# A change to a kernel

A Trainium2 kernel in Tile. Each change is traced through the code before it is run; then its result is given, and at the end why.

## The reference

~~~python
import math
import jax
import jax.numpy as jnp
from jax import lax
import numpy as np
D_MODEL = 1024
BATCH = 1
SEQ = 1024
DEPTH = 1
CHUNK = 64
Q_BLOCK = 128
ATT_HEADS = 8
HEAD_DIM = 64
ATT_WIDTH = ATT_HEADS * HEAD_DIM
LRU_WIDTH = D_MODEL - ATT_WIDTH
LRU_BLOCKS = 8
LRU_BLOCK_DIM = LRU_WIDTH // LRU_BLOCKS
CONV_WIDTH = 4
LRU_C = 8.0
D_FF = -(-8 * D_MODEL // (3 * 256)) * 256
IN_WIDTH = 3 * ATT_WIDTH + ATT_HEADS + 2 * LRU_WIDTH
NORM_EPS = 1e-6
kernel_name = "hymba_fox_rglru_swiglu_layer"
def rmsnorm(x, g):
    xf = x.astype(jnp.float32)
    y = xf * lax.rsqrt(jnp.mean(xf * xf, axis=-1, keepdims=True) + NORM_EPS)
    return (y * g.astype(jnp.float32)).astype(x.dtype)
def forgetting_attention(q, k, v, cum_logf):
    seq = q.shape[2]
    scale = 1.0 / math.sqrt(HEAD_DIM)
    outs = []
    for start in range(0, seq, Q_BLOCK):
        end = start + Q_BLOCK
        qb = q[:, :, start:end]
        kb = k[:, :, :end]
        vb = v[:, :, :end]
        s = jnp.einsum('bhqd,bhkd->bhqk', qb, kb).astype(jnp.float32) * scale
        s = s + (cum_logf[:, :, start:end, None] - cum_logf[:, :, None, :end])
        mask = jnp.arange(start, end)[:, None] >= jnp.arange(end)[None, :]
        s = jnp.where(mask[None, None], s, -jnp.inf)
        p = jax.nn.softmax(s, axis=-1).astype(vb.dtype)
        outs.append(jnp.einsum('bhqk,bhkd->bhqd', p, vb))
    return jnp.concatenate(outs, axis=2)
def causal_depthwise_conv(x, w, b):
    seq = x.shape[1]
    xp = jnp.pad(x, ((0, 0), (CONV_WIDTH - 1, 0), (0, 0)))
    y = b
    for j in range(CONV_WIDTH):
        y = y + xp[:, j:j + seq] * w[j]
    return y
def _lin_combine(c1, c2):
    a1, b1 = c1
    a2, b2 = c2
    return a1 * a2, a2 * b1 + b2
def rg_lru(x, w_a, b_a, w_x, b_x, lam):
    bsz, seq, ch = x.shape
    xb = x.reshape(bsz, seq, LRU_BLOCKS, LRU_BLOCK_DIM)
    gate_a = jnp.einsum('bsnd,nde->bsne', xb, w_a).reshape(bsz, seq, ch) + b_a
    gate_x = jnp.einsum('bsnd,nde->bsne', xb, w_x).reshape(bsz, seq, ch) + b_x
    r = jax.nn.sigmoid(gate_a.astype(jnp.float32))
    i = jax.nn.sigmoid(gate_x.astype(jnp.float32))
    log_a = -LRU_C * r * jax.nn.softplus(-lam.astype(jnp.float32))
    a = jnp.exp(log_a)
    u = jnp.sqrt(-jnp.expm1(2.0 * log_a)) * (i * x.astype(jnp.float32))
    _, h = lax.associative_scan(_lin_combine, (a, u), axis=1)
    return h.astype(x.dtype)
def setup_inputs(seed: int = 0) -> dict:
    key = jax.random.key(seed)
    ks = jax.random.split(key, 20)
    f32 = jnp.float32
    nrm = lambda k, shape, s: jax.random.normal(k, shape, f32) * s
    x = jax.random.normal(ks[0], (BATCH, SEQ, D_MODEL), f32)
    norm1_g = 1.0 + nrm(ks[1], (DEPTH, D_MODEL), 0.02)
    w_in = nrm(ks[2], (DEPTH, D_MODEL, IN_WIDTH), D_MODEL ** -0.5)
    q_norm_g = 1.0 + nrm(ks[3], (DEPTH, HEAD_DIM), 0.02)
    k_norm_g = 1.0 + nrm(ks[4], (DEPTH, HEAD_DIM), 0.02)
    b_f = 2.0 + nrm(ks[5], (DEPTH, ATT_HEADS), 0.5)
    conv_w = nrm(ks[6], (DEPTH, CONV_WIDTH, LRU_WIDTH), CONV_WIDTH ** -0.5)
    conv_b = nrm(ks[7], (DEPTH, LRU_WIDTH), 0.01)
    w_a = nrm(ks[8], (DEPTH, LRU_BLOCKS, LRU_BLOCK_DIM, LRU_BLOCK_DIM), LRU_BLOCK_DIM ** -0.5)
    b_a = nrm(ks[9], (DEPTH, LRU_WIDTH), 0.01)
    w_x = nrm(ks[10], (DEPTH, LRU_BLOCKS, LRU_BLOCK_DIM, LRU_BLOCK_DIM), LRU_BLOCK_DIM ** -0.5)
    b_x = nrm(ks[11], (DEPTH, LRU_WIDTH), 0.01)
    ac = jax.random.uniform(ks[12], (DEPTH, LRU_WIDTH), f32, 0.9, 0.999)
    a0 = ac ** (1.0 / LRU_C)
    lam = jnp.log(a0) - jnp.log1p(-a0)
    attn_out_g = 1.0 + nrm(ks[13], (DEPTH, ATT_WIDTH), 0.02)
    lru_out_g = 1.0 + nrm(ks[14], (DEPTH, LRU_WIDTH), 0.02)
    w_out = nrm(ks[15], (DEPTH, D_MODEL, D_MODEL), D_MODEL ** -0.5)
    norm2_g = 1.0 + nrm(ks[16], (DEPTH, D_MODEL), 0.02)
    w_gate = nrm(ks[17], (DEPTH, D_MODEL, D_FF), D_MODEL ** -0.5)
    w_up = nrm(ks[18], (DEPTH, D_MODEL, D_FF), D_MODEL ** -0.5)
    w_down = nrm(ks[19], (DEPTH, D_FF, D_MODEL), D_FF ** -0.5)
    return {"x": x, "norm1_g": norm1_g, "w_in": w_in, "q_norm_g": q_norm_g,
            "k_norm_g": k_norm_g, "b_f": b_f, "conv_w": conv_w, "conv_b": conv_b,
            "w_a": w_a, "b_a": b_a, "w_x": w_x, "b_x": b_x, "lam": lam,
            "attn_out_g": attn_out_g, "lru_out_g": lru_out_g, "w_out": w_out,
            "norm2_g": norm2_g, "w_gate": w_gate, "w_up": w_up, "w_down": w_down}
def reference(x, norm1_g, w_in, q_norm_g, k_norm_g, b_f, conv_w, conv_b, w_a, b_a,
              w_x, b_x, lam, attn_out_g, lru_out_g, w_out, norm2_g, w_gate, w_up,
              w_down):
    bsz, seq, _ = x.shape
    split_at = [ATT_WIDTH, 2 * ATT_WIDTH, 3 * ATT_WIDTH, 3 * ATT_WIDTH + ATT_HEADS,
                3 * ATT_WIDTH + ATT_HEADS + LRU_WIDTH]
    for l in range(DEPTH):
        h = rmsnorm(x, norm1_g[l])
        proj = h @ w_in[l]
        q, k, v, f_logit, lru_x, lru_gate = jnp.split(proj, split_at, axis=-1)
        q = rmsnorm(q.reshape(bsz, seq, ATT_HEADS, HEAD_DIM), q_norm_g[l])
        k = rmsnorm(k.reshape(bsz, seq, ATT_HEADS, HEAD_DIM), k_norm_g[l])
        v = v.reshape(bsz, seq, ATT_HEADS, HEAD_DIM)
        q, k, v = (t.transpose(0, 2, 1, 3) for t in (q, k, v))
        log_f = jax.nn.log_sigmoid(f_logit.astype(jnp.float32) + b_f[l].astype(jnp.float32))
        cum_logf = jnp.cumsum(log_f, axis=1).transpose(0, 2, 1)
        att = forgetting_attention(q, k, v, cum_logf)
        att = att.transpose(0, 2, 1, 3).reshape(bsz, seq, ATT_WIDTH)
        xc = causal_depthwise_conv(lru_x, conv_w[l], conv_b[l])
        hr = rg_lru(xc, w_a[l], b_a[l], w_x[l], b_x[l], lam[l])
        rec = hr * jax.nn.gelu(lru_gate)
        mixed = jnp.concatenate([rmsnorm(att, attn_out_g[l]), rmsnorm(rec, lru_out_g[l])], axis=-1)
        x = x + mixed @ w_out[l]
        h2 = rmsnorm(x, norm2_g[l])
        x = x + (jax.nn.silu(h2 @ w_gate[l]) * (h2 @ w_up[l])) @ w_down[l]
    return x
_drawn_inputs = setup_inputs
def setup_inputs(seed=0):
    import zlib
    import numpy as np
    out = dict(_drawn_inputs(seed))
    spreads = {}
    factors = {'q_norm_g': 5.483,
     'k_norm_g': 6.994,
     'b_a': 21.635,
     'b_x': 8.0,
     'attn_out_g': 58.458,
     'lru_out_g': 66.734,
     'norm2_g': 14.359}
    for name, (base, spread) in spreads.items():
        noise = np.random.default_rng([zlib.crc32(name.encode()), seed]).standard_normal(out[name].shape)
        drawn = base * np.exp(spread * noise) if base else spread * noise
        out[name] = jnp.asarray(drawn.astype(out[name].dtype))
    for name, factor in factors.items():
        out[name] = (out[name] * factor).astype(out[name].dtype)
    return out
~~~

## The kernel

This version passes the check below. Parts that the changes do not touch are left out, as marked.

~~~python
import math
from contextlib import ExitStack
import concourse.bass as bass
import concourse.tile as tile
from concourse import mybir
from concourse.masks import make_identity
from concourse._compat import with_exitstack
F32 = mybir.dt.float32
F32R = mybir.dt.float32r
BF16 = mybir.dt.bfloat16
I32 = mybir.dt.int32
AF = mybir.ActivationFunctionType
ALU = mybir.AluOpType
AX = mybir.AxisListType
PSUM = bass.MemoryType.PSUM
DRAM = bass.MemoryType.DRAM
P = 128
S = 1024
D = 1024
H = 8
HD = 64
AW = 512
FF = 2816
NB = S // P
KC = D // P
NFT = FF // P
EPS = 1e-6
NEG = -1e30
@with_exitstack
def hymba_layer(ctx: ExitStack, tc: tile.TileContext, x, norm1_g, w_in, q_norm_g, k_norm_g, b_f,
# ... lines 31 to 33 left out
    act, dve, pool, pe, sp = nc.scalar, nc.vector, nc.gpsimd, nc.tensor, nc.sync
    def f32(ap):
        return ap.bitcast(F32)
    cp = ctx.enter_context(tc.tile_pool(name="cp", bufs=1))
    sl = ctx.enter_context(tc.tile_pool(name="sl", bufs=1))
    dr = ctx.enter_context(tc.tile_pool(name="dr", bufs=1, space=DRAM))
    psp = ctx.enter_context(tc.tile_pool(name="psp", bufs=1, space=PSUM))
    def slot(tag, name, dt=F32, shape=(P, 1024)):
        return sl.tile(list(shape), dt, tag=tag, name=name)
    def big(tag, name, shape=(P, 4, 1024)):
        return sl.tile(list(shape), F32R, tag=tag, name=name)
    BANKS = {"st": 3, "o": 2, "mx": 2, "tr": 1}
    A4, B4 = ("st", "st", "st", "tr"), ("o", "o", "mx", "mx")
    def bank(tag, name):
        return psp.tile([P, 512], F32, tag=tag, name=name, bufs=BANKS[tag])
    cyc = [0]
    def any_bank(name, tags=("st", "st", "st", "o", "o", "mx")):
        cyc[0] += 1
        return bank(tags[cyc[0] % len(tags)], name)
    def split(src, h, l, gain=None):
        if gain is None:
            act.copy(out=h, in_=src)
            dve.tensor_sub(out=l, in0=src, in1=f32(h))
        else:
            act.activation(out=h, in_=src, func=AF.Copy, scale=gain)
            dve.scalar_tensor_tensor(out=l, in0=src, scalar=gain, in1=f32(h), op0=ALU.mult, op1=ALU.subtract)
    def rstd(out_t, ss, n, neghalf):
        dve.tensor_scalar(out=out_t, in0=ss, scalar1=1.0 / n, scalar2=EPS, op0=ALU.mult, op1=ALU.add)
        pool.tensor_tensor(out=out_t, in0=out_t, in1=neghalf, op=ALU.pow)
    def rstd_newton(y, ss, n, w):
        v, t = nt[:, 0, :w], nt[:, 1, :w]
        dve.tensor_scalar(out=v, in0=ss, scalar1=1.0 / n, scalar2=EPS, op0=ALU.mult, op1=ALU.add)
        dve.tensor_scalar(out=t.bitcast(I32), in0=v.bitcast(I32), scalar1=1, scalar2=None, op0=ALU.logical_shift_right)
        dve.tensor_scalar(out=y.bitcast(I32), in0=t.bitcast(I32), scalar1=-1, scalar2=0x5F3759DF, op0=ALU.mult, op1=ALU.add)
        for _ in range(3):
            dve.tensor_mul(out=t, in0=y, in1=y)
            dve.scalar_tensor_tensor(out=t, in0=t, scalar=-0.5, in1=v, op0=ALU.mult, op1=ALU.mult)
            dve.scalar_tensor_tensor(out=y, in0=t, scalar=1.5, in1=y, op0=ALU.add, op1=ALU.mult)
    def hs(half):
        return slice(half * 512, (half + 1) * 512)
    xt = [None] * NB
    def load_x(b):
        xt[b] = slot(("q%d" % b) if b < 4 else ("k%d" % (b - 4)), f"xt{b}")
        sp.dma_start(out=xt[b], in_=x[0, b * P:(b + 1) * P, :])
    grow = slot("r3", "grow")
    sp.dma_start(out=grow[0:1, :], in_=norm1_g[0:1, :])
    load_x(0)
    load_x(1)
    ones1 = cp.tile([P, P], F32, name="ones1")
# ... lines 83 to 87 left out
    neghalf = cp.tile([P, 64], F32, name="neghalf")
    pool.memset(neghalf, -0.5)
    ident = cp.tile([P, P], F32, name="ident")
    make_identity(nc, ident)
    identb = cp.tile([P, P], BF16, name="identb")
    mq = cp.tile([P, P], BF16, name="mq")
    mk = cp.tile([P, 2 * P], BF16, name="mk")
    NV = 42
    vrow = slot("q3", "vrow", F32, (NV, P))
    vcol = cp.tile([P, NV], F32, name="vcol")
    bft = cp.tile([P, H], F32, name="bft")
    nlc = cp.tile([P, 4], F32, name="nlc")
    rsR = cp.tile([P, NB], F32, name="rsR")
    rsA = cp.tile([P, NB], F32, name="rsA")
    ss1 = cp.tile([P, NB], F32, name="ss1")
    rs1 = cp.tile([P, NB], F32, name="rs1")
    ss2 = cp.tile([P, NB], F32, name="ss2")
    rs2 = cp.tile([P, NB], F32, name="rs2")
    fz = cp.tile([P, H, NB], F32, name="fz")
    Ag, Lg, CW, CB, BA, BX, LM, QG, KG = 0, 4, 8, 24, 28, 32, 36, 40, 41
    def col(i):
        return vcol[:, i:i + 1]
    fd = dr.tile([2, H, S], F32, name="fd")
    rd = dr.tile([H, S], F32, name="rd")
    x1d = dr.tile([S, D], F32, name="x1d")
    def small_constants():
# ... lines 114 to 118 left out
        for r0, n, src in ((Ag, 4, attn_out_g), (Lg, 4, lru_out_g), (CB, 4, conv_b), (BA, 4, b_a), (BX, 4, b_x), (LM, 4, lam)):
            sp.dma_start(out=vrow[r0:r0 + n, :], in_=src[0].rearrange("(t p) -> t p", p=P))
        sp.dma_start(out=vrow[CW:CW + 16, :], in_=conv_w[0].rearrange("j (t p) -> (j t) p", p=P))
        for r0, src in ((QG, q_norm_g), (KG, k_norm_g)):
            for o in range(2):
                sp.dma_start(out=vrow[r0:r0 + 1, o * HD:(o + 1) * HD], in_=src[0:1, :])
        sp.dma_start(out=bft, in_=b_f[0:1, :].broadcast_to([P, H]))
# ... lines 126 to 130 left out
        e4 = cp.tile([P, 4], F32, name="e4")
        d4 = cp.tile([P, 4], F32, name="d4")
        p4 = cp.tile([P, 4], F32, name="p4")
# ... lines 134 to 142 left out
    s2t = cp.tile([P, 64], F32, name="s2t")
    nt = cp.tile([P, 2, 16], F32, name="nt")
    def atanh(p_t, z, n):
        s2 = s2t[:, :n]
        dve.tensor_mul(out=s2, in0=z, in1=z)
        dve.tensor_scalar(out=p_t, in0=s2, scalar1=1.0 / 17, scalar2=None, op0=ALU.mult)
        for c in (15, 13, 11, 9, 7, 5, 3):
            dve.scalar_tensor_tensor(out=p_t, in0=p_t, scalar=1.0 / c, in1=s2, op0=ALU.add, op1=ALU.mult)
        dve.scalar_tensor_tensor(out=p_t, in0=p_t, scalar=1.0, in1=z, op0=ALU.add, op1=ALU.mult)
    def transposed_split(xn, b, dst):
        for kg in range(2):
            ps = any_bank(f"tp{b}_{kg}")
            for j in range(4):
                kc = kg * 4 + j
                pe.transpose(ps[:, j * P:(j + 1) * P], xn[:, kc * P:(kc + 1) * P], ident)
            h, l = dst(b, kg)
            split(ps.rearrange("p (k t) -> p k t", k=4), h, l)
# ... lines 160 to 176 left out
        def dst(b, kg):
            if b < 4:
                return hA[:, kg * 4:kg * 4 + 4, ts], hB[kg][:, :, ts]
            return hC[:, kg * 4:kg * 4 + 4, ts], hD[kg][:, :, ts]
        transposed_split(xn, b, dst)
    VW = 65
    KA, QA, KB, QB = range(4)
    sets = [None, None]
    QM = [None, None]
# ... lines 186 to 189 left out
    def prep(p):
        c, cc = p // 2, (p % 2) * P
        for nm, src, g, th, tl in (("k", kn, KG, "x0", "x1"), ("q", qn, QG, "x2", "x3")):
            h = slot(th, f"{nm}h{p}", F32R)
            l = slot(tl, f"{nm}l{p}", F32R)
            for half in range(2):
                ps = bank("st" if p == 0 and half else "tr", f"tr{p}{nm}{half}")
                for b in range(4):
                    pe.transpose(ps[:, b * P:(b + 1) * P], src[c][half][:, b, cc:cc + P], ident)
                split(ps, h[:, hs(half)], l[:, hs(half)], gain=col(g))
            stage[nm + "h"], stage[nm + "l"] = h, l
    kbs = [None] * 3
    def load_max(h):
        p, o = h // 2, h % 2
        rows = slice(o * HD, (o + 1) * HD)
        for dst, src in ((QM[o][:HD, :], "qh"), (kbs[h % 3][:HD, :], "kh")):
            sp.dma_start(out=f32(dst), in_=f32(stage[src][rows, :]))
        sp.dma_start(out=f32(kbs[h % 3][65:67, :]), in_=fd[:, h, :])
    def load_rest(h):
        o, s = h % 2, sets[h % 2]
        rows = slice(o * HD, (o + 1) * HD)
        for dst, src in ((s[:HD, QA, :], "qh"), (s[:HD, KA, :], "kh"), (s[:HD, QB, :], "ql"), (s[HD:, KA, :], "kl"),
                         (s[HD:, QA, :], "qh")):
            sp.dma_start(out=f32(dst), in_=f32(stage[src][rows, :]))
    def max_steps(h):
        s, qm, kb = sets[h % 2], QM[h % 2], kbs[h % 3]
        nm = cp.tile([P, 16], F32, tag="nm", name=f"nm{h}", bufs=2)
        steps = []
        def mk_step(qb):
            def step():
                n = qb + 1
                for ch, (j0, j1) in enumerate([(0, min(n, 4))] + ([(4, n)] if n > 4 else [])):
                    nk = (j1 - j0) * P
                    ps = bank("mx", f"mx{h}_{qb}_{ch}")
                    w = max(nk, 256)
                    diag = j1 == n
                    pe.matmul(ps[:, :w], qm[:67, qb * P:(qb + 1) * P], kb[:67, j0 * P:j0 * P + w], start=True, stop=not diag)
                    if diag:
                        pe.matmul(ps[:, nk - P:nk], identb, mq, start=False, stop=True)
                    dve.tensor_reduce(out=nm[:, ch * 8 + qb:ch * 8 + qb + 1], in_=ps[:, :nk], axis=AX.X, op=ALU.max, negate=True)
            return step
        def rows(half):
            def step():
                if half:
                    dve.tensor_tensor(out=nm[:, 4:8], in0=nm[:, 4:8], in1=nm[:, 12:16], op=ALU.min)
                ps = bank("mx", f"mt{h}{half}")
                pe.transpose(ps[:4, :P], nm[:, 4 * half:4 * half + 4], ident)
                mr = cp.tile([4, P], F32R, tag="mr", name=f"mr{h}{half}", bufs=4)
                act.copy(out=mr, in_=ps[:4, :P])
                sp.dma_start(out=f32(s[64:65, QB, hs(half)]), in_=f32(mr))
            return step
# ... lines 241 to 245 left out
    def sumsq_to_rstd(sq, dst, n, ps, b0=0, b1=NB):
        for b in range(b0, b1):
            pe.matmul(ps[:, b:b + 1], sq[:, b * P:(b + 1) * P], ones1[:, 0:1], start=True, stop=True)
        rstd_newton(dst[:, b0:b1], ps[:, b0:b1], n, b1 - b0)
    with tc.tile_pool(name="pp", bufs=1) as pp:
        CH = {"g0": (2056, 256), "g1": (2312, 256), "x0": (1544, 256), "x1": (1800, 256), "k0": (512, 256), "k1": (768, 256),
              "q0": (0, 256), "q1": (256, 256), "v0": (1024, 256), "v1": (1280, 256)}
        ORDER = ["g0", "g1", "x0", "x1", "v0", "v1", "k0", "k1", "q0", "q1"]
        W = {}
        def load_w(c):
            c0, n = CH[c]
            q = []
            for kk in range(4):
# ... lines 259 to 262 left out
                else:
                    raw = pp.tile([P, 2, 264], F32, tag="wr", name=f"wr{c}_{kk}", bufs=3)
# ... lines 265 to 272 left out
                else:
                    h = pp.tile([P, 2, 264], F32R, tag="wh", name=f"wh{c}_{kk}", bufs=6)
                    l = pp.tile([P, 2, 264], F32R, tag="wl", name=f"wl{c}_{kk}", bufs=6)
# ... lines 276 to 279 left out
        def next_w(c):
            i = ORDER.index(c) + 1
            if i < len(ORDER):
                load_w(ORDER[i])
# ... lines 284 to 320 left out
        G = [slot("s%d" % t, f"G{t}") for t in range(4)]
        def evac_g(c):
            def f(ps, t2, ts):
                act.activation(out=G[2 * c + t2][:, ts], in_=ps, func=AF.Gelu_apprx_tanh)
            return f
# ... lines 326 to 337 left out
        for g, src in ((0, w_a), (1, w_x)):
# ... lines 339 to 342 left out
        sqR = cp.tile([P, S], F32, tag="sqacc", name="sqR")
# ... lines 344 to 346 left out
        def evac_x(c):
            def f(ps, t2, ts):
                act.copy(out=xr[2 * c + t2][:, ts], in_=ps)
            return f
        xcs = {}
        def lru_conv(t):
            xc = slot(("x0", "k0", "x0", "k2")[t], f"xc{t}")
            act.activation(out=xc, in_=xr[t], func=AF.Identity, scale=col(CW + 12 + t), bias=col(CB + t))
            for d in (1, 2, 3):
                dve.scalar_tensor_tensor(out=xc[:, d:], in0=xr[t][:, :S - d], scalar=col(CW + 4 * (3 - d) + t), in1=xc[:, d:], op0=ALU.mult, op1=ALU.add)
            xs = [slot(tag, f"xs{t}{half}", F32R, (P, 2, 512)) for half, tag in enumerate(("x1", "r%d" % t))]
            for half in range(2):
                split(xc[:, hs(half)], xs[half][:, 0], xs[half][:, 1])
            xcs[t] = xc, xs
# ... lines 361 to 365 left out
            def piece(half, g, dst, bias):
                def f():
                    ps = bank(("tr", "mx")[g], f"lg{t}{half}{g}")
                    for m, (a, v) in enumerate(((wgh, 0), (wgh, 1), (wgl, 0))):
                        pe.matmul(ps, a[:, g, t, :], xss[half][:, v], start=(m == 0), stop=(m == 2))
                    act.activation(out=dst[:, hs(half)], in_=ps, func=AF.Sigmoid, bias=col(bias + t))
                return f
            return [piece(half, g, dst, bias) for half in range(2) for g, (dst, bias) in enumerate(((r, BA), (i, BX)))]
        def lru(t):
            xc, xss, r, i = xcs[t]
            e = pp.tile([P, S], F32, tag="sq", name=f"e{t}")
# ... lines 377 to 397 left out
        n2lc = cp.tile([P, 4], F32, name="n2lc")
        dve.tensor_scalar(out=n2lc, in0=nlc, scalar1=-2.0, scalar2=None, op0=ALU.mult)
        lnhalf = cp.tile([P, 1], F32, name="lnhalf")
        pool.memset(lnhalf, -math.log(2.0))
        def evac_v(c):
            def f(ps, b):
                act.copy(out=vn[c][b // 4][:, b % 4, :], in_=ps[:, :256])
            return f
        def evac_qk(c, dst, nm):
            def f(ps, b):
# ... lines 408 to 410 left out
                if b % 4 == 3:
                    o = dst[c][b // 4].rearrange("p b (h d) -> p (b h) d", d=HD)
                    if (nm, c, b) == ("q", 1, 7):
                        sq = cp.tile([P, 16, HD], F32, tag="sqacc", name="sqlast")
                    else:
                        sq = pp.tile([P, 16, HD], F32, tag="sq", name=f"sq{nm}{c}{b}")
                    act.activation(out=sq, in_=o, func=AF.Square)
                    rs = cp.tile([P, 16], F32, tag="rs", name=f"rs{nm}{c}{b}", bufs=2)
# ... lines 419 to 422 left out
        def alloc(dst, c, tag):
            for half in range(2):
                dst[c][half] = slot("%s%d" % (tag, 2 * c + half), f"{tag}n{c}{half}", F32, (P, 4, 256))
        def proj_vkq(c, dst, evac, n=256, mid=None, hooks=(), late=None):
            next_w(c)
            alloc(dst, int(c[1]), c[0])
# ... lines 429 to 442 left out
        def log_f():
            dve.tensor_add(out=fz, in0=fz, in1=bft.unsqueeze(2).broadcast_to([P, H, NB]))
            z = fz.rearrange("p h b -> p (h b)")
            ft_ = cp.tile([P, 64], F32, name="ft_")
            fe = cp.tile([P, 64], F32, name="fe")
            fp = cp.tile([P, 64], F32, name="fp")
# ... lines 449 to 485 left out
        def lru_mid(t):
            def f():
                if t < 3:
                    lru_conv(t + 1)
                lru(t)
            return f
# ... lines 492 to 494 left out
        def f1():
            fes[0] = log_f()
# ... lines 497 to 499 left out
        def first_head():
            sets[0] = big("hA", "set0")
            qms = big("hB", "qms", (P, 2, 1024))
            QM[0], QM[1] = qms[:, 0, :], qms[:, 1, :]
            for n in (KB, QB):
                pool.memset(f32(sets[0][64:67, n, :]), 1.0)
            pool.memset(f32(qms[64:67, 0:2, :]), 1.0)
            pool.memset(f32(qms[64:65, 0:2, :]), 0.0)
            kbs[0] = sets[0][:, KB, :]
            load_max(0)
            load_rest(0)
# ... lines 511 to 522 left out
    az = az_stack.enter_context(tc.tile_pool(name="az", bufs=1))
    kb2 = az.tile([P, S], F32R, name="kb2")
# ... lines 525 to 527 left out
    for i in range(2):
        vh = az.tile([P, NB + 1, VW], F32R, name=f"vh{i}")
        vl = az.tile([P, NB + 1, VW], F32R, name=f"vl{i}")
# ... lines 531 to 534 left out
    sqA = cp.tile([P, S], F32, tag="sqacc", name="sqA")
    def vprep(h):
        c, cc = h // 4, (h % 4) * HD
        vh, vl = vsets[h % 2]
        for half in range(2):
            src = vn[c][half][:, :, cc:cc + HD]
            h_, l_ = vh[:, half * 4:half * 4 + 4, :HD], vl[:, half * 4:half * 4 + 4, :HD]
            act.copy(out=h_, in_=src)
            pool.tensor_sub(out=l_, in0=src, in1=f32(h_))
# ... lines 544 to 546 left out
    def att_steps(h):
# ... lines 548 to 553 left out
        def mk_step(half, j):
            jmax = 4 * half + 3
            def scores():
# ... lines 557 to 561 left out
                N = 512 - off
# ... lines 563 to 568 left out
                pt = az.tile([P, 512], F32, tag="pt", name=f"pt{h}_{half}_{j}", bufs=3)
# ... lines 570 to 579 left out
            def pv():
# ... lines 581 to 586 left out
                if j == jmax:
                    if o == 0 and half == 0:
                        attr[p] = az.tile([P, S], F32, tag="attr", name=f"attr{p}")
                        dqs[p] = cp.tile([P, 4, 4], F32, tag="dq", name=f"dq{p}", bufs=2)
                    oe = az.tile([VW, 512], F32, tag="oe", name=f"oe{h}{half}", bufs=2)
# ... lines 592 to 599 left out
    def finish_pair(p):
        rb = spread(p, (0, 1))
        a = attr[p]
        atth[p] = slot("q%d" % p, f"atth{p}", F32R)
        attl[p] = slot("k%d" % p, f"attl{p}", F32R)
        pool.tensor_mul(out=a, in0=a, in1=rb)
        split(a, atth[p], attl[p], gain=col(Ag + p))
        if p == 0:
            act.activation(out=sqA, in_=a, func=AF.Square)
        else:
            act.activation(out=rb, in_=a, func=AF.Square)
            pool.tensor_add(out=sqA, in0=sqA, in1=rb)
    def spread(p, heads):
        o0, o1 = heads[0], heads[-1] + 1
        dq = dqs[p][:, 2 * o0:2 * o1, :]
        dve.reciprocal(out=dq, in_=dq)
        sp.dma_start(out=rd[2 * p + o0:2 * p + o1, :].rearrange("o (f p i) -> p (o f) i", f=2, i=4), in_=dq)
        rb = az.tile([P, S], F32, tag="rb", name=f"rb{p}")
        for o in heads:
            sp.dma_start(out=rb[o * HD:(o + 1) * HD, :], in_=rd[2 * p + o:2 * p + o + 1, :].broadcast_to([HD, S]))
        return rb
    def finish_6():
        rb = spread(3, (0,))
        pool.tensor_mul(out=attr[3][:HD, :], in0=attr[3][:HD, :], in1=rb[:HD, :])
    def finish_half(half, oe):
# ... lines 625 to 627 left out
        ps = bank("mx", f"den{half}")
# ... lines 629 to 632 left out
        ps = bank("mx", f"rec{half}")
# ... lines 634 to 637 left out
        rb = az.tile([P, S], F32, tag="rb", name=f"rbl{half}")
# ... lines 639 to 642 left out
    def fill_load(c4):
        t = big("hF", f"worec{c4}", (P, 2, 4, 256))
        for k2 in (0, 2):
            raw = az.tile([P, 2, 256], F32, tag="wor", name=f"wor{c4}{k2}", bufs=2)
            sp.dma_start(out=raw, in_=w_out[0, (4 + k2) * P:(6 + k2) * P, c4 * 256:(c4 + 1) * 256].rearrange("(k p) c -> p k c", p=P))
            split(raw, t[:, 0, k2:k2 + 2, :], t[:, 1, k2:k2 + 2, :])
        wr_tile[0] = t
    def fill_unit(c4, b):
        cs = slice(c4 * 256, (c4 + 1) * 256)
        xp = az.tile([P, 256], F32, tag="xp", name=f"xp{c4}{b}", bufs=2)
        sp.dma_start(out=xp, in_=x[0, b * P:(b + 1) * P, cs])
        ps = bank("tr", f"fl{c4}{b}")
# ... lines 655 to 661 left out
        sp.dma_start(out=x1d[b * P:(b + 1) * P, cs], in_=xp)
# ... lines 663 to 666 left out
    FILL = (4, 8, 4, 6, 6, 1, 3, 9)
    LAG = (3, 3, 2, 3, 2, 3, 3, 2)
    RATE = (9, 12, 10, 10, 8, 9, 9, 12)
    VP = (1, 3, 10, 6, 5, 6, 6, 1)
    FIN = (3, 11, 10, 11, 8, 7, 3, 2)
    woa = []
    def load_wa(kc, half):
        if half == 0:
            if kc == 0:
                wr_tile[1] = big("hA", "wah")
            woa.append((wr_tile[1][:, kc, :], slot("x%d" % kc, f"wal{kc}", F32R)))
        h, l = woa[kc]
        raw = az.tile([P, 512], F32, tag="wor", name=f"woa{kc}{half}", bufs=2)
        sp.dma_start(out=raw, in_=w_out[0, kc * P:(kc + 1) * P, hs(half)])
        split(raw, h[:, hs(half)], l[:, hs(half)])
    vprep(0)
    pend = []
    for h in range(H):
# ... lines 685 to 712 left out
        if h == 6:
            while fills:
                fills.pop(0)()
            x1b = [sl.tile([P, 2, 1024], F32, tag=t, name="x1" + t) for t in ("hB", "hF")]
# ... lines 717 to 721 left out
    def mm_out(groups):
        for kc in range(4):
            wh, wl = woa[kc]
            for ps, b, half in groups:
                bh, bl = atth[kc][:, b * P:(b + 1) * P], attl[kc][:, b * P:(b + 1) * P]
                for m, (a, r) in enumerate(((bh, wh), (bl, wh), (bh, wl))):
                    pe.matmul(ps, a, r[:, hs(half)], start=(kc == 0 and m == 0), stop=(kc == 3 and m == 2))
    az_stack.close()
    NPR = NFT // 2
    gz = ctx.enter_context(tc.tile_pool(name="gz", bufs=1))
    def slots4(t, nm):
        q = [slot("%s%d" % (t, i), f"{nm}{i}", F32R, (P, 2, 512)) for i in range(4)]
        return q[:2], q[2:]
    def half_pair(ta, tb, nm):
        return tuple((t[:, :2], t[:, 2:]) for t in (big(ta, nm + ta, (P, 4, 512)), big(tb, nm + tb, (P, 4, 512))))
    def one_big(t, nm):
        t = big(t, nm, (P, 8, 512))
        return (t[:, 0:2], t[:, 2:4]), (t[:, 4:6], t[:, 6:8])
    def chunk(t, k):
        return t[k // 2][:, k % 2, :]
    B11 = one_big("hC", "B11")
    B21 = half_pair("hD", "hE", "B21")
    B12 = slots4("s", "B12")
    B22 = slots4("r", "B22")
    B = {(0, 0): B11, (0, 1): B12, (1, 0): B21, (1, 1): B22}
    raws = {}
    def load_raw(nm, n):
        src = w_gate if nm == "g" else w_up
        for j in range(2):
            raw = slot("v%d" % (2 * (nm == "u") + j), f"{nm}raw{n}{j}", F32, (P, 4, 256))
            sp.dma_start(out=raw, in_=src[0, j * 512:(j + 1) * 512, n * 256:(n + 1) * 256].rearrange("(k p) c -> p k c", p=P))
            raws[nm, j] = raw
    def blk(nm, i, j):
        return raws[nm, j][:, :, i * P:(i + 1) * P]
    def op_tiles(name):
        return (gz.tile([P, 4, P], F32R, tag="ah", name=name + "h", bufs=7),
                gz.tile([P, 4, P], F32R, tag="al", name=name + "l", bufs=7))
    def make_op(src, name):
        h, l = op_tiles(name)
        split(src, h, l)
        return h, l
    gd = dr.tile([NFT, P, S], F32, name="gd")
    gts = {}
    def g_tiles(n):
        gts[n] = [slot("x%d" % (2 * (n % 2) + i), f"g{n}{i}") for i in range(2)]
    def spill(n, i):
        f, g = 2 * n + i, gts[n][i]
        sp.dma_start(out=gd[f], in_=g)
        if f < ND:
            s3 = tz.tile([P, 512], F32, tag="s3", name=f"s3_{f}", bufs=2)
            dve.tensor_sub(out=s3, in0=g[:, :512], in1=g[:, 512:])
            sp.dma_start(out=sd[f], in_=s3)
    def product(ps, ops, bb, first, last):
        ah, al = ops
        m = 0
        for k in range(4):
            for a, b in ((ah, bb[0]), (ah, bb[1]), (al, bb[0])):
                pe.matmul(ps, a[:, k, :], chunk(b, k), start=first and m == 0, stop=last and m == 11)
                m += 1
    def classic(nm, i, half, ops):
        ps = any_bank(f"c{nm}{i}{half}", A4)
        for j in range(2):
            product(ps, ops[nm, i, j], B[j, half], j == 0, j == 1)
        g = gts[0][i][:, hs(half)]
        if nm == "g":
            act.activation(out=g, in_=ps, func=AF.Silu)
        else:
            dve.tensor_mul(out=g, in0=g, in1=ps)
    ops0 = {}
    def classic_ops(i):
        for nm in "gu":
            for j in range(2):
                ops0[nm, i, j] = make_op(blk(nm, i, j), f"c{nm}{i}{j}")
    with tc.tile_pool(name="nz", bufs=1) as nz:
        g2 = nz.tile([P, D], F32, name="g2")
        sp.dma_start(out=g2, in_=norm2_g[0:1, :].broadcast_to([P, D]))
        for b in range(4, NB):
            sp.dma_start(out=x1[b], in_=x1d[b * P:(b + 1) * P, :])
        x2d = dr.tile([S, D], F32, name="x2d")
        def norm2_block(b):
            xn = nz.tile([P, D], F32, tag="xn", name=f"x2n{b}", bufs=1)
            act.activation(out=xn, in_=x1[b], func=AF.Square, accum_out=ss2[:, b:b + 1])
            rstd(rs2[:, b:b + 1], ss2[:, b:b + 1], D, neghalf[:, 0:1])
            dve.scalar_tensor_tensor(out=xn, in0=x1[b], scalar=rs2[:, b:b + 1], in1=g2, op0=ALU.mult, op1=ALU.mult)
            ts = slice((b % 4) * P, (b % 4 + 1) * P)
            for kg in range(4):
                ps = any_bank(f"t2{b}{kg}", A4)
                for j in range(2):
                    kc = kg * 2 + j
                    pe.transpose(ps[:, j * P:(j + 1) * P], xn[:, kc * P:(kc + 1) * P], ident)
                h, l = (t[kg % 2][:, :, ts] for t in B[kg // 2, b // 4])
                split(ps[:, :256].rearrange("p (k t) -> p k t", k=2), h, l)
        for b0, nb in ((0, 2), (2, 1), (3, 1), (4, 1), (5, 1), (6, 1), (7, 1)):
            groups = [(any_bank(f"wa{b}{half}", B4), b, half) for b in range(b0, b0 + nb) for half in range(2)]
            mm_out(groups)
            if b0 in (0, 3):
                sumsq_to_rstd(sqA, rsA, AW, bank("tr", f"ssA{b0}"), *((0, 4) if b0 == 0 else (4, 8)))
            for ps, b, half in groups:
                dve.scalar_tensor_tensor(out=x1[b][:, hs(half)], in0=ps, scalar=rsA[:, b:b + 1], in1=x1[b][:, hs(half)], op0=ALU.mult, op1=ALU.add)
            for b in range(b0, b0 + nb):
                sp.dma_start(out=x2d[b * P:(b + 1) * P, :], in_=x1[b])
            for b in ((0, 1) if b0 == 2 else (b0 - 1,) if b0 else ()):
                norm2_block(b)
            if b0 == 5:
# ... lines 826 to 828 left out
                classic_ops(0)
        g_tiles(0)
        seq = ("o1 g00 N7 ta0 g10 rw tb0 ta1 g11 tb1 ta2 g01 tb2 ta3 mk0 u00 tb3 mk1 u01 mk2 u10 sp0 mk3 mk4 u11 mk5 sp1 "
               "mk6").split()
        i7 = seq.index("N7")
        for q in seq[:i7]:
            classic_ops(1) if q == "o1" else classic(q[0], int(q[1]), int(q[2]), ops0)
        norm2_block(7)
    tz = ctx.enter_context(tc.tile_pool(name="tz", bufs=1))
    def temp(name):
        return tz.tile([P, 512], F32, tag="sf", name=name, bufs=4)
    ND = NFT // 2
    TD = {"T1": 0, "T3": 1, "T4": 2, "T2": 3}
    td = dr.tile([ND, P, 4, 512], F32, name="td")
    sd = dr.tile([ND, P, 512], F32, name="sd")
    wds = {}
    def load_wd(f):
        wds[f] = wd = tz.tile([P, 4, 512], F32, tag="wd", name=f"wd{f}", bufs=1)
        for i in range(2):
            rows = slice((ND * i + f) * P, (ND * i + f + 1) * P)
            sp.dma_start(out=wd[:, 2 * i:2 * i + 2, :], in_=w_down[0, rows, :].rearrange("p (j c) -> p j c", j=2))
    def sum_wd(f, m):
        wd = wds[f]
        o, a, b = ((0, 1, 0), (1, 3, 1), (3, 3, 0), (2, 2, 3))[m]
        dve.tensor_sub(out=wd[:, o, :], in0=wd[:, a, :], in1=wd[:, b, :])
        if m == 3:
            sp.dma_start(out=td[f], in_=wd)
    T1 = slots4("q", "T1")
    T2 = slots4("k", "T2")
    T3 = one_big("hA", "T3")
    T4 = half_pair("hB", "hF", "T4")
    def ck(t, k):
        return chunk(t[0], k), chunk(t[1], k)
    tsum = {}
    def t_sums(k):
        if k % 2 == 0:
            t = tz.tile([P, 4, 512], F32, tag="wd", name=f"ts{k}", bufs=1)
            u = [t[:, i, :] for i in range(4)]
        else:
            u = [temp(f"ts{k}{i}") for i in range(4)]
        for i, blk_ in enumerate((B11, B12, B21, B22)):
            h, l = ck(blk_, k)
            dve.tensor_add(out=u[i], in0=f32(h), in1=f32(l))
        for o, x_, y_ in ((0, 1, 0), (1, 3, 1), (3, 3, 0), (2, 2, 3)):
            dve.tensor_sub(out=u[o], in0=u[x_], in1=u[y_])
        tsum[k] = u
    def t_split(k):
        for i, t in ((3, T2), (0, T1), (1, T3), (2, T4)):
            split(tsum[k][i], *ck(t, k))
    class Step:
        def __init__(self, nm, n):
            self.nm, self.n, self.ops, self.S = nm, n, {}, None
        def sums(self):
            def s4(x):
                return x.rearrange("p (k c) -> p k c", k=4)
            nm, n = self.nm, self.n
            s1, s2, s3, s4_ = (s4(temp(f"S{i}{nm}{n}")) for i in range(1, 5))
            pool.tensor_add(out=s1, in0=blk(nm, 1, 0), in1=blk(nm, 1, 1))
            pool.tensor_sub(out=s2, in0=s1, in1=blk(nm, 0, 0))
            pool.tensor_sub(out=s4_, in0=blk(nm, 0, 1), in1=s2)
            pool.tensor_sub(out=s3, in0=blk(nm, 0, 0), in1=blk(nm, 1, 0))
            self.S = s1, s2, s3, s4_
        def make(self, i):
            nm = self.nm
            if i == 0:
                self.sums()
            src = (lambda: blk(nm, 0, 0), lambda: blk(nm, 0, 1), lambda: self.S[1], lambda: self.S[0],
                   lambda: self.S[3], lambda: self.S[2], lambda: blk(nm, 1, 1))[i]()
            self.ops[i] = make_op(src, f"a{nm}{self.n}{i}")
        def run(self, after):
            nm, n = self.nm, self.n
            up = nm == "u"
            banks = B4 if up else A4
            tp, tu = (slot("s%d" % (2 * up + i), f"pu{nm}{n}{i}") for i in range(2))
            p1, p5, u1, u2 = tp[:, :512], tp[:, 512:], tu[:, :512], tu[:, 512:]
            if not up:
                g_tiles(n)
            G = {(i, j): gts[n][i][:, hs(j)] for i in range(2) for j in range(2)}
            def result(i, j, x, y, tmp):
                g = G[i, j]
                if up:
                    dve.tensor_add(out=tmp, in0=x, in1=y)
                    dve.tensor_mul(out=g, in0=g, in1=tmp)
                else:
                    dve.tensor_add(out=g, in0=x, in1=y)
                    act.activation(out=g, in_=g, func=AF.Silu)
            for i in range(7):
                ps = any_bank(f"P{nm}{n}{i}", banks)
                product(ps, self.ops[i], (B11, B21, T2, T1, B22, T3, T4)[i], True, True)
                if i == 0:
                    act.copy(out=p1, in_=ps)
                elif i == 1:
                    result(0, 0, p1, ps, u2)
                elif i == 2:
                    dve.tensor_add(out=u1, in0=p1, in1=ps)
                elif i == 3:
                    act.copy(out=p5, in_=ps)
                    pool.tensor_add(out=p1, in0=u1, in1=p5)
                elif i == 4:
                    result(0, 1, p1, ps, p1)
                    if up:
                        spill(n, 0)
                elif i == 5:
                    dve.tensor_add(out=u2, in0=u1, in1=ps)
                    result(1, 1, u2, p5, p5)
                else:
                    result(1, 0, u2, ps, u2)
                    if up:
                        spill(n, 1)
                after(i)
    for q in seq[i7 + 1:]:
        if q == "o1":
            classic_ops(1)
        elif q[0] in "gu":
            classic(q[0], int(q[1]), int(q[2]), ops0)
        elif q == "rw":
            load_raw("g", 1)
            load_raw("u", 1)
            steps = [Step(nm, n) for n in range(1, NPR) for nm in "gu"]
        elif q[:2] == "mk":
            steps[0].make(int(q[2]))
        else:
            {"ta": t_sums, "tb": t_split, "sp": lambda i: spill(0, i)}[q[:2]](int(q[2]))
    UNITS = {"hA": 8, "hC": 8, "hB": 4, "hD": 4, "hE": 4, "hF": 4}
    raw = {}
    held = {}
    def places(*tags):
        r = []
        for t in tags:
            n = UNITS.get(t, 2)
            u = slot(t, "d" + t, F32, (P, n, 512))
            r += [(u, i) for i in range(n)]
        return r
    def at(pl, b):
        u, m = pl[b]
        return u[:, m, :]
    def load_d(nm, k0, pl):
        held[nm, k0] = pl
        i, j = int(nm[1]) - 1, int(nm[-1]) - 1
        while pl:
            u, m0 = pl[0]
            m = 1
            while m < min(4, len(pl)) and pl[m][0] is u and pl[m][1] == m0 + m:
                m += 1
            if nm in TD:
                src = td[k0:k0 + m, :, TD[nm], :].rearrange("f p c -> p f c")
            elif nm == "S3":
                src = sd[k0:k0 + m].rearrange("f p t -> p f t")
            elif nm[0] == "A":
                f0 = ND * j + k0
                src = gd[f0:f0 + m, :, hs(i)].rearrange("f p t -> p f t")
            else:
                f0 = ND * i + k0
                src = w_down[0, f0 * P:(f0 + m) * P, hs(j)].rearrange("(f p) c -> p f c", p=P)
            sp.dma_start(out=u[:, m0:m0 + m, :], in_=src)
            for _ in range(m):
                raw[nm, k0] = at(pl, 0)
                pl = pl[1:]
                k0 += 1
    PRODUCTS = (("P1", "A11", "B11"), ("P2", "A12", "B21"), ("P7", "S3", "T3"), ("P5", "S1", "T1"), ("P6", "S2", "T2"),
                ("P3", "S4", "B22"), ("P4", "A22", "T4"))
    dsteps = [(nm, a_, b_, k) for nm, a_, b_ in PRODUCTS for k in range(ND)]
    SUMS = {"S1": ("add", "A21", "A22", "A21"), "S2": ("sub", "A21", "A11", "A21"), "S4": ("sub", "A12", "A21", "A12")}
    sum_d, src_d, ops_d = {}, {}, {}
    def sum_of(nm, k):
        if nm not in SUMS:
            return raw[nm, k]
        if (nm, k) not in sum_d:
            op, x_, y_, to = SUMS[nm]
            u = raw[to, k]
            (dve.tensor_add if op == "add" else dve.tensor_sub)(out=u, in0=raw[x_, k], in1=raw[y_, k])
            sum_d[nm, k] = u
        return sum_d[nm, k]
    def source(n):
        if n < len(dsteps):
            _, a_, b_, k = dsteps[n]
            src_d[n] = sum_of(a_, k), sum_of(b_, k)
    def operand(n, i):
        if n < len(dsteps):
            h, l = (t.rearrange("p k c -> p (k c)") for t in op_tiles(f"d{n}{i}"))
            split(src_d[n][i], h, l)
            ops_d[n, i] = h, l
    x2t = {}
    def load_x2(i, j, pl):
        x2t[i, j] = pl
        for b in range(4):
            sp.dma_start(out=at(pl, b), in_=x2d[(4 * i + b) * P:(4 * i + b + 1) * P, hs(j)])
    def write(i, j, b, src):
        sp.dma_start(out=out[0, (4 * i + b) * P:(4 * i + b + 1) * P, hs(j)], in_=src)
    last = {}
    def end_step(i):
        if i == 0:
            load_d("A11", 0, places("v2", "v3"))
            load_d("B11", 0, places("v0", "v1"))
            load_d("A11", 4, places("x3"))
            load_d("B11", 4, places("x2"))
            for n in range(3):
                source(n)
        elif i == 1:
            load_d("A11", 6, places("hE"))
            load_d("B11", 6, places("hD"))
        elif i == 2:
            last["k0"] = places("k0")
            load_d("A11", 10, last["k0"][:1])
            load_d("B11", 10, last["k0"][1:])
            load_d("B21", 0, places("hC"))
        elif i == 3:
            load_d("A12", 0, places("k1", "k2", "k3", "q0"))
        elif i == 4:
            load_d("A12", 8, places("q1"))
            load_d("B21", 8, places("q2"))
        elif i == 5:
            load_d("S3", 0, places("r0", "r1", "r2", "r3"))
        if i < 6:
            operand(i // 2, i % 2)
    for k, st in enumerate(steps):
        def after(i):
            f, m = divmod(7 * k + i - 4, 12)
            if 0 <= f < ND:
                if m == 0:
                    load_wd(f)
                elif 7 <= m < 11:
                    sum_wd(f, m - 7)
            if k + 1 < len(steps):
                steps[k + 1].make(i)
            else:
                end_step(i)
        if st.n + 1 < NPR:
            load_raw(st.nm, st.n + 1)
        st.run(after)
    sq2 = cp.tile([P, 2, 512], F32, tag="sqacc", name="sq2")
    hf = places("hF")
    hb = places("hB")
    q3 = places("q3")
    four = hf[1:] + [(sq2, 0)]
    load_d("A12", 10, q3[:1])
    load_d("B21", 10, q3[1:])
    load_x2(0, 0, four)
    load_d("S3", 8, places("x1"))
    load_d("S3", 10, hf[:1])
    load_d("A21", 0, places("hA"))
    load_d("A22", 0, places("s0", "s1", "s2", "s3"))
    load_d("A21", 8, places("x0"))
    load_d("A21", 10, hb[3:])
    load_d("A22", 8, hb[:3])
    NEXT = {("P1", 3): (("T3", 0, "B11", 0),), ("P1", 5): (("T3", 4, "B11", 4),), ("P1", 8): (("T3", 6, "B11", 6),),
            ("P1", 10): (("T3", 10, "B11", 10),),
            ("P2", 7): (("T1", 0, "B21", 0),), ("P2", 9): (("T1", 8, "B21", 8),), ("P2", 10): (("T1", 10, "B21", 10),),
            ("P7", 7): (("T2", 0, "S3", 0),), ("P7", 9): (("T2", 8, "S3", 8),), ("P7", 10): (("T2", 10, "S3", 10),),
            ("P5", 0): (("B22", 0, "T3", 0), ("B22", 4, "T3", 4), ("B22", 6, "T3", 6), ("B22", 10, None, 0)),
            ("P6", 0): (("T4", 0, "T1", 0), ("T4", 8, "T1", 8), ("T4", 10, "T1", 10))}
    set0, set1 = A4, B4
    BANK = {"P1": set0, "P3": set0}
    AHEAD = 2
    acc = {}
    val = {}
    def add(x_, b, y_):
        dve.tensor_add(out=at(x_, b), in0=at(x_, b), in1=at(y_, b))
    for n, (nm, a_, b_, pos) in enumerate(dsteps):
        begin, end = pos == 0, pos == ND - 1
        if begin:
            acc[nm] = [bank(t, f"{nm}{b}") for b, t in enumerate(BANK.get(nm, set1))]
        source(n + AHEAD + 1)
        if n + AHEAD > 2:
# ... lines 1093 to 1148 left out
_INS = ["x", "norm1_g", "w_in", "q_norm_g", "k_norm_g", "b_f", "conv_w", "conv_b", "w_a", "b_a", "w_x", "b_x", "lam",
        "attn_out_g", "lru_out_g", "w_out", "norm2_g", "w_gate", "w_up", "w_down"]
_OUTS = [((1, 1024, 1024), "float32")]
def kernel(**inputs):
# ... lines 1153 to 1159 left out
    for name in _INS:
        a = _np.ascontiguousarray(inputs[name])
        arrays[f"in_{name}_dram"] = a
        args.append(nc.dram_tensor(f"in_{name}_dram", a.shape, _mybir.dt.from_np(a.dtype), kind="ExternalInput").ap())
    for i, (shape, dtype) in enumerate(_OUTS):
        dt = _mybir.dt.from_np(_np.dtype(dtype))
        args.append(nc.dram_tensor(f"out_{i}_dram", shape, dt, kind="ExternalOutput").ap())
# ... lines 1167 to 1171 left out
~~~

## The check

Each version is built for the chip and then run in the instruction-level simulator with its race detector on. The run must end, and the outputs must be finite and agree with the reference within bounds. A version can fail by a data race, a semaphore race, a deadlock, NaN or inf, wrong values, a read of memory that it has not written, or a refusal by the build. The simulator fills memory that was never written with NaN and refuses most reads of bytes that still belong to an earlier tile. Tile gives a tile its slot at its first write; tiles of one tag take their slots in the order in which the code first writes them, while other ready work may be reordered; a deadlock over slots is found when the kernel is built.

## Change 1, to the kernel above

~~~diff
--- before.py
+++ after.py
@@ -771,12 +771,12 @@
             s3 = tz.tile([P, 512], F32, tag="s3", name=f"s3_{f}", bufs=2)
             dve.tensor_sub(out=s3, in0=g[:, :512], in1=g[:, 512:])
             sp.dma_start(out=sd[f], in_=s3)
-    def product(ps, ops, bb, first, last):
+    def product(ps, ops, bb, first, last, more=False):
         ah, al = ops
         m = 0
         for k in range(4):
             for a, b in ((ah, bb[0]), (ah, bb[1]), (al, bb[0])):
-                pe.matmul(ps, a[:, k, :], chunk(b, k), start=first and m == 0, stop=last and m == 11)
+                pe.matmul(ps, a[:, k, :], chunk(b, k), start=first and m == 0, stop=last and m == 11, skip_group_check=more)
                 m += 1
     def classic(nm, i, half, ops):
         ps = any_bank(f"c{nm}{i}{half}", A4)
@@ -829,7 +829,7 @@
                 classic_ops(0)
         g_tiles(0)
         seq = ("o1 g00 N7 ta0 g10 rw tb0 ta1 g11 tb1 ta2 g01 tb2 ta3 mk0 u00 tb3 mk1 u01 mk2 u10 sp0 mk3 mk4 u11 mk5 sp1 "
-               "mk6").split()
+               "mk6 wd0").split()
         i7 = seq.index("N7")
         for q in seq[:i7]:
             classic_ops(1) if q == "o1" else classic(q[0], int(q[1]), int(q[2]), ops0)
@@ -873,7 +873,7 @@
             dve.tensor_sub(out=u[o], in0=u[x_], in1=u[y_])
         tsum[k] = u
     def t_split(k):
-        for i, t in ((3, T2), (0, T1), (1, T3), (2, T4)):
+        for i, t in ((0, T1), (3, T2), (1, T3), (2, T4)):
             split(tsum[k][i], *ck(t, k))
     class Step:
         def __init__(self, nm, n):
@@ -885,54 +885,51 @@
             s1, s2, s3, s4_ = (s4(temp(f"S{i}{nm}{n}")) for i in range(1, 5))
             pool.tensor_add(out=s1, in0=blk(nm, 1, 0), in1=blk(nm, 1, 1))
             pool.tensor_sub(out=s2, in0=s1, in1=blk(nm, 0, 0))
+            pool.tensor_sub(out=s3, in0=blk(nm, 0, 0), in1=blk(nm, 1, 0))
             pool.tensor_sub(out=s4_, in0=blk(nm, 0, 1), in1=s2)
-            pool.tensor_sub(out=s3, in0=blk(nm, 0, 0), in1=blk(nm, 1, 0))
             self.S = s1, s2, s3, s4_
         def make(self, i):
             nm = self.nm
             if i == 0:
                 self.sums()
-            src = (lambda: blk(nm, 0, 0), lambda: blk(nm, 0, 1), lambda: self.S[1], lambda: self.S[0],
-                   lambda: self.S[3], lambda: self.S[2], lambda: blk(nm, 1, 1))[i]()
+            src = (lambda: blk(nm, 0, 0), lambda: self.S[0], lambda: self.S[1], lambda: blk(nm, 0, 1),
+                   lambda: self.S[2], lambda: self.S[3], lambda: blk(nm, 1, 1))[i]()
             self.ops[i] = make_op(src, f"a{nm}{self.n}{i}")
         def run(self, after):
             nm, n = self.nm, self.n
             up = nm == "u"
-            banks = B4 if up else A4
+            x_, z_, w_ = (any_bank(f"P{nm}{n}{i}", B4 if up else A4) for i in range(3))
             tp, tu = (slot("s%d" % (2 * up + i), f"pu{nm}{n}{i}") for i in range(2))
-            p1, p5, u1, u2 = tp[:, :512], tp[:, 512:], tu[:, :512], tu[:, 512:]
+            p1, p5, u1 = tp[:, :512], tp[:, 512:], tu[:, :512]
             if not up:
                 g_tiles(n)
             G = {(i, j): gts[n][i][:, hs(j)] for i in range(2) for j in range(2)}
-            def result(i, j, x, y, tmp):
+            def result(i, j, x, y=None):
                 g = G[i, j]
                 if up:
-                    dve.tensor_add(out=tmp, in0=x, in1=y)
-                    dve.tensor_mul(out=g, in0=g, in1=tmp)
+                    if y is not None:
+                        dve.tensor_add(out=y, in0=x, in1=y)
+                        x = y
+                    dve.tensor_mul(out=g, in0=g, in1=x)
                 else:
-                    dve.tensor_add(out=g, in0=x, in1=y)
-                    act.activation(out=g, in_=g, func=AF.Silu)
-            for i in range(7):
-                ps = any_bank(f"P{nm}{n}{i}", banks)
-                product(ps, self.ops[i], (B11, B21, T2, T1, B22, T3, T4)[i], True, True)
-                if i == 0:
-                    act.copy(out=p1, in_=ps)
-                elif i == 1:
-                    result(0, 0, p1, ps, u2)
-                elif i == 2:
-                    dve.tensor_add(out=u1, in0=p1, in1=ps)
+                    if y is not None:
+                        dve.tensor_add(out=g, in0=x, in1=y)
+                        x = g
+                    act.activation(out=g, in_=x, func=AF.Silu)
+            for i, (ps, bb) in enumerate(((x_, B11), (z_, T1), (x_, T2), (w_, B21), (x_, T3), (z_, B22), (x_, T4))):
+                product(ps, self.ops[i], bb, i in (0, 1, 3), True, i in (2, 4, 5, 6))
+                if i < 3:
+                    act.copy(out=(p1, p5, u1)[i], in_=ps)
                 elif i == 3:
-                    act.copy(out=p5, in_=ps)
-                    pool.tensor_add(out=p1, in0=u1, in1=p5)
+                    result(0, 0, ps, p1)
                 elif i == 4:
-                    result(0, 1, p1, ps, p1)
+                    result(1, 1, ps, p5)
+                elif i == 5:
+                    result(0, 1, ps, u1)
                     if up:
                         spill(n, 0)
-                elif i == 5:
-                    dve.tensor_add(out=u2, in0=u1, in1=ps)
-                    result(1, 1, u2, p5, p5)
                 else:
-                    result(1, 0, u2, ps, u2)
+                    result(1, 0, ps)
                     if up:
                         spill(n, 1)
                 after(i)
@@ -948,7 +945,7 @@
         elif q[:2] == "mk":
             steps[0].make(int(q[2]))
         else:
-            {"ta": t_sums, "tb": t_split, "sp": lambda i: spill(0, i)}[q[:2]](int(q[2]))
+            {"ta": t_sums, "tb": t_split, "sp": lambda i: spill(0, i), "wd": load_wd}[q[:2]](int(q[2]))
     UNITS = {"hA": 8, "hC": 8, "hB": 4, "hD": 4, "hE": 4, "hF": 4}
     raw = {}
     held = {}
@@ -1043,7 +1040,7 @@
             operand(i // 2, i % 2)
     for k, st in enumerate(steps):
         def after(i):
-            f, m = divmod(7 * k + i - 4, 12)
+            f, m = divmod(7 * k + i + 1, 13)
             if 0 <= f < ND:
                 if m == 0:
                     load_wd(f)
~~~

### Trace

1. The hunks, in order.
 - `product` gains `more`, passed to each matmul as `skip_group_check`.
 - `seq` gains a last item, `wd0`.
 - `t_split` now writes T1 (tags q) before T2 (tags k).
 - `sums` writes s3 before s4_ (tag sf, 4 slots). `make` reorders its seven sources.
 - `run` takes three banks instead of seven, accumulates several products in x_ and z_, drops half of `tu`, and reorders B11..T4. `result` is rewritten.
 - The dispatch dictionary gains "wd".
 - The `after` schedule changes from `7 * k + i - 4` over 12 to `7 * k + i + 1` over 13 (tag wd, DRAM td).

2. Algebra. Old results: G00 = P1 + A12·B21, U1 = P1 + S2·T2, G01 = U1 + S1·T1 + S4·B22, U2 = U1 + S3·T3, G11 = U2 + S1·T1, G10 = U2 + A22·T4.
 New trips:
 - i=0: x = A11·B11, copied to p1.
 - i=1: z = S1·T1, copied to p5.
 - i=2: x += S2·T2, so x = U1, copied to u1.
 - i=3: w = A12·B21; G00 = w + p1.
 - i=4: x += S3·T3, so x = U2; G11 = x + p5.
 - i=5: z += S4·B22; G01 = z + u1.
 - i=6: x += A22·T4; G10 = x.
 All four agree with the old ones.

3. Does `make` supply those operands? New sources: 0 `blk(nm, 0, 0)`, 1 `self.S[0]`, 2 `self.S[1]`, 3 `blk(nm, 0, 1)`, 4 `self.S[2]`, 5 `self.S[3]`, 6 `blk(nm, 1, 1)`. With `self.S = s1, s2, s3, s4_` they are A11, S1, S2, A12, S3, S4, A22, matching `bb` position by position. s4_ needs s2, which is written two lines earlier on the same engine; Tile tracks that dependency.

4. Accumulation flags. `first` is true for i in (0, 1, 3), so each bank's first matmul has start=True over 128 x 512 fp32, the whole bank. This clears the bits and the write sets them all again. Trips 2, 4, 6 on x_ and 5 on z_ have start=False, so they add to the stored sum. The Trainium skill states that `last_mm` has no effect on the bits and that a synchronised read in the middle of a group is allowed. ACT and DVE only read these banks. `more` is true for exactly (2, 4, 5, 6), the trips that reopen a stopped group. Whether the builder takes the keyword is not visible in the printed lines; no printed line contradicts it.

5. Do x_, z_ and w_ collide? They come from three consecutive `any_bank` calls. In A4 the worst cyclic window is st, st, st against 3 slots; others are two st and tr. In B4 any window has at most two o and two mx, each with 2 slots. First writes happen in order x_, z_, w_, the order of creation. `after` calls no bank function, so g and u steps keep to disjoint tags. The next g step's x_ waits for readers of an earlier g step, all of which come earlier in the code.

6. Overwrite of a bank before its copy: `act.copy(out=(p1, p5, u1)[i], in_=ps)` reads x_ at i=0, and PE writes x_ again at i=2. Same tile, so Tile makes PE wait. Likewise u1 before i=4, G11's add before i=6, and p5's copy before i=5. No access is unordered.

7. Operand legality in `result`. In the u branch `tensor_add(out=y, in0=x, in1=y)` has one PSUM input, with y in SBUF and exact in-place overlap; the mul with x=ps also has one PSUM input. In the g branch ACT reads ps or g. VectorE may take one tensor from PSUM, as the Trainium skill says. p1 is consumed at i=3, p5 at i=4, u1 at i=5, each after its copy; no removed name (u2) remains.

8. Spills. Row 0 holds G00 (i=3) and G01 (i=5); `spill(n, 0)` is at i=5. Row 1 holds G11 (i=4) and G10 (i=6); `spill(n, 1)` is at i=6. Both come after their writes.

9. wd schedule. `wd0` misses "gu", "rw" and "mk" and reaches the dictionary, giving load_wd(0). Tag wd held ts0 and ts2; `tb2` is earlier in seq, so the slot can be freed.
 - k=0, i=0 gives 1: f=0, m=1, nothing.
 - k=0, i=6 gives 7: sum_wd(0, 0). k=1, i=0..2 give 8..10: sums 1..3 and td[0].
 - k=1, i=5 gives 13: load_wd(1), after td[0].
 - k=18, i=3 gives 130: load_wd(10).
 - The last, k=19, i=6, gives 140 = 10·13 + 10: sum_wd(10, 3) writes td[10].
 All 11 rows are done exactly. The td reads start with `("T3", 0, ...)` in NEXT, after the steps.

10. Slots of sf. ts3 holds all four until tb3, yet mk0's `sums` stands before tb3. Could new mk1, which needs S1, close a cycle? Pool waits for tb3; tb3 uses ACT and DVE and needs only ts3 and the T tiles. In seq, tb3 precedes mk1, so the split of S1 sits behind the freeing splits. mk0's own split reads a raw block, not a sum. No cycle. The order of T1 and T2 inside tb3 only changes which slot is freed first.

11. ah/al slots. step k's operand i is last read by product i; `after(i)` then makes step k+1's operand i. Seven slots and the same order on both sides, so nothing waits on a later product.

12. Tail reuse: which trip last reads each tile that `end_step` replaces?
 - end_step(0): v and x2, x3 (n=9's g tiles, already spilled).
 - end_step(1): hE and hD, the home of B21. B21 is now read at i=3, two trips later, where it was read at i=1. Is the old data overwritten?
 - end_step(2): k0 (T2, read at 2) and hC (B11, read at 0). 3 and 4: k1..k3 and q tags (T2, T1). 5: r tags (B22, read at 5).
 - After the loop: hA (T3, read at 4), hB and hF (T4, read at 6).

13. Following hE/hD. The new tiles' first write is a DMA that must wait for B21's release, and the release depends on all accessors, product 3 included. So the data is safe, and the question becomes a cycle. Product 3 of k=19 needs ops[3] made in step 18, bank w_, and PE progress through product 2, hence copy p1. ACT's queue also carries operand(0, 0) and operand(0, 1), whose data is from v0..v3, loaded in end_step(0), ahead of the hE DMA on the same queue. sum_wd's td DMA and the spills come later and nothing in product 3 needs them. sources 0..2 use positions 0..2, in v tags. operand(1, x) at i=2, 3 uses those as well. Thus the DMA merely waits; time is lost, no cycle.

14. Correction to the worry over `tu`: its second half is never written and never read, so no unwritten read follows. `G` reads in the u step use gts of the same n, written in the g step just before.

15. Weighing. The algebra, bits, slots and td coverage all hold. Riskiest is the hD/hE load placed ahead of B21's last read at i=3; it closes no cycle because nothing that product 3 needs depends on that load. The remaining doubt is the builder's keyword. The forecast is a pass.

Verdict before the run: it passes the check (chance of passing: 85 in 100).

### Result

The version produced NaN or inf.

~~~text
NonfiniteError: gd_5423 has 65536 nan elements, 50%
~~~

## Trying a fix

The message names a `gd` access whose elements are NaN in 65536 places, 50%. One such access is a two-row load of 2 x 128 x 512 = 131072 elements, with one row unwritten. `end_step(4)` issues exactly that: `load_d("A12", 8, places("q1"))` has j = 1, so f0 = 11 + 8 = 19, and it reads `gd[19:21, :, hs(0)]`. Row 20 is n = 10, i = 0. The change moves the up step's `spill(n, 0)` from trip 4 to trip 5, since G01 is now finished at trip 5. But `after(4)` still calls `end_step(4)`, so the load precedes row 20's only write in program order and Tile has no earlier write to make it wait for. The load must follow that spill. Moving the spill back would store an unfinished G01, so the load moves to `end_step(5)`. The other `gd` loads inside `end_step` stop at row 18, and row 21 is loaded after the loop.

~~~diff
--- before.py
+++ after.py
@@ -1033,7 +1033,7 @@
             load_d("A12", 0, places("k1", "k2", "k3", "q0"))
         elif i == 4:
-            load_d("A12", 8, places("q1"))
             load_d("B21", 8, places("q2"))
         elif i == 5:
+            load_d("A12", 8, places("q1"))
             load_d("S3", 0, places("r0", "r1", "r2", "r3"))
         if i < 6:
~~~

`after(5)` runs once `spill(10, 0)` stands in the code, so Tile orders the read of rows 19 and 20 behind both writes. The q1 slot held T1, last read at trip 1, and A12 is first used after the loop, so no slot or space is added. The remaining risk is the `hD` and `hE` loads placed ahead of B21's read at trip 3, which the build has accepted, and any tolerance or group check that the NaN hid. Chance of passing: 88 in 100.

The patched version passed the check.

The run confirms that the load had to stand after `spill(10, 0)`, and shows that no second fault fails the check; the patched version was not run on a chip. The patch cures the fault: the DMA now has the wait for its data. It keeps the whole change and gives up only one trip of prefetch for the `q1` tile. The `hD` and `hE` loads needed no mending to pass.

## Why change 1 failed

Tile's dependencies follow code order: a read of a DRAM tile waits for the writes that stand before it in the code, and owes no wait to a later one. In the passing kernel `spill(n, 0)` stood at i = 4, ahead of `after(i)` in the same trip, and that alone protected the load.

By the code, a chip would be harmed too (not run): A12 position 9 would hold whatever DRAM had, feeding P2 and, through S4, P3.

The trace in hindsight. Step 8 stopped short. It saw `spill(n, 0)` at i=5 and closed with "Both come after their writes", which is true, but it checked only that the two halves of each row were ready and never who reads `gd` afterwards.

Step 12 then walked the `end_step` trips, but asked only which SBUF tile each load replaces. For i = 4 it gave the q tags and did not evaluate the source, so the DRAM rows were taken as already written.

The printed code settled it: `f0 = ND * j + k0` gives the first row, `f, g = 2 * n + i, gts[n][i]` gives the row that each spill writes, and `after(i)` closes the trip. Step 13's remark that the spills come later and nothing in product 3 needs them is true, but looks at the wrong consumer.

The algebra, flag and schedule counts of steps 2, 4 and 9 recount correctly. The builder's keyword, named as the remaining doubt in step 15, was not the failure: the patched version keeps it and passes.

To carry over. When a change moves a store to a DRAM scratch tensor later in the code, compute the exact rows that each load takes from the tensor, prefetches in the last trip included, and check that each load that needs the stored rows still stands after the store in code order.
